# A change to a kernel

A Trainium2 kernel in Tile for eight cores. Each change is traced through the code before it is run; then its result is given, and at the end why.

## The inputs

From the reference program:

~~~python
D_MODEL = 1024
BATCH = 1
SEQ = 512
DEPTH = 2
N_A_LAYERS = DEPTH // 2
N_B_LAYERS = DEPTH - N_A_LAYERS
MEM_LEN = 256
MEM_HEADS = 4
MEM_HEAD_DIM = 64
MEM_W = MEM_HEADS * MEM_HEAD_DIM
MIX_W = D_MODEL
MAIN_W = MIX_W - MEM_W
GLA_HEADS = 4
GLA_DV = MAIN_W // GLA_HEADS
GLA_DK = GLA_DV // 2
GLA_RANK = 16
GLA_GATE_NORM = 16.0
GLA_CHUNK = 16
NSA_HEADS = 12
NSA_GROUPS = 4
NSA_HEAD_DIM = MAIN_W // NSA_HEADS
NSA_REP = NSA_HEADS // NSA_GROUPS
CMP_BLOCK = 32
CMP_STRIDE = 16
CMP_HIDDEN = 128
SEL_BLOCK = 64
SEL_TOPK = 16
WINDOW = 512
Q_BLOCK = 64
REL_BUCKETS = 32
REL_MAX_DIST = 128
FFN_DIM = 2816
CONV_WIDTH = 3
EPS = 1e-6
GLA_SIZES = (GLA_HEADS * GLA_DK, GLA_HEADS * GLA_DK, GLA_HEADS * GLA_DV, GLA_HEADS * GLA_DV, GLA_RANK, MEM_W)
GLA_IN = sum(GLA_SIZES)
NSA_SIZES = (NSA_HEADS * NSA_HEAD_DIM, NSA_HEADS * 3, MEM_W)
NSA_IN = sum(NSA_SIZES)
SHARED_KV_W = 6 * NSA_GROUPS * NSA_HEAD_DIM
kernel_name = 'hybrid_gla_nsa_yoco_trunk'
~~~

The reference program's inputs, by name, type and shape, before any split over the cores:

~~~text
x: bfloat16 [1, 512, 1024]
mem: bfloat16 [1, 256, 1024]
norm_mix: bfloat16 [2, 1024]
norm_mem: bfloat16 [2, 1024]
w_mem_kv: bfloat16 [2, 1024, 512]
w_out: bfloat16 [2, 1024, 1024]
norm_ffn: bfloat16 [2, 1024]
w_up: bfloat16 [2, 1024, 5632]
conv_w: bfloat16 [2, 3, 5632]
conv_b: bfloat16 [2, 5632]
w_down: bfloat16 [2, 2816, 1024]
gla_w_in: bfloat16 [1, 1024, 2576]
gla_w_gate_up: bfloat16 [1, 16, 384]
gla_b_gate: bfloat16 [1, 384]
gla_out_norm: bfloat16 [1, 192]
nsa_w_in: bfloat16 [1, 1024, 1060]
kv_norm: bfloat16 [1024]
w_kv_shared: bfloat16 [1024, 1536]
cmp_pos: bfloat16 [2, 32, 64]
cmp_w1: bfloat16 [2, 2048, 128]
cmp_b1: bfloat16 [2, 128]
cmp_w2: bfloat16 [2, 128, 64]
cmp_b2: bfloat16 [2, 64]
rel_bias: bfloat16 [32, 12]
final_norm: bfloat16 [1024]
~~~

## The kernel

This version passes the check below. Parts that the changes do not touch are left out, as marked.

~~~python
import math
import numpy as np
import ml_dtypes
import concourse.bass as bass
import concourse.tile as tile
from concourse import mybir
BF = mybir.dt.bfloat16
F32 = mybir.dt.float32
F32R = mybir.dt.float32r
I32 = mybir.dt.int32
ACT = mybir.ActivationFunctionType
ALU = mybir.AluOpType
AX = mybir.AxisListType
G8 = [list(range(8))]
EPS = 1e-6
NEG = -1e30
def input_shard_spec():
    return {}
def _bucket(d):
    d = np.maximum(d, 0)
    large = 16 + (
        np.log(np.maximum(d, 1).astype(np.float32) / np.float32(16))
        / np.float32(math.log(128 / 16))
        * np.float32(16)
    ).astype(np.int32)
    large = np.minimum(large, 31)
    return np.where(d < 16, d, large)
def kernel(tc, ins, outs):
# ... lines 29 to 39 left out
    CI, CJ, CM, CO = 0, 128, 256, 320
# ... lines 41 to 57 left out
    toe_d = nc.dram_tensor("toe_scratch", [3, 1024], BF)
# ... lines 59 to 62 left out
    with contextlib.ExitStack() as es:
        W = es.enter_context(tc.sbuf_pool(name="wts", bufs=1))
        A = es.enter_context(tc.sbuf_pool(name="acts", bufs=1))
        PS = es.enter_context(tc.psum_pool(name="ps", bufs=4))
        cur = {}
        def open_pool(name):
            st = contextlib.ExitStack()
            cur["p"] = st.enter_context(tc.sbuf_pool(name=name, bufs=1, reuse_waits="tile"))
            cur["st"] = st
        def close_pool():
            cur["st"].close()
        class _Stage:
            def tile(self, *a, **k):
                return cur["p"].tile(*a, **k)
        L = _Stage()
        def psum(shape, dt=F32, tag="ps", bufs=None):
            kw = {} if bufs is None else {"bufs": bufs}
            return PS.tile(shape, dt, name="psb", tag=tag, **kw)
        def mm(o, l, r, start=True, stop=True):
            nc.tensor.matmul(o, l, r, start=start, stop=stop)
        VD = BF
        VP = BF
        VM = BF
        open_pool("l0")
        ENG = mybir.EngineType
        man = contextlib.ExitStack()
        man.enter_context(tc.manual_schedule(engines={ENG.PE, ENG.DVE, ENG.Activation, ENG.SP}))
        D = nc.sync.dma_start
        DA = nc.scalar.dma_start
        DG = nc.gpsimd.dma_start
        def kview(ap):
            return ap.rearrange("(k p) m -> p k m", p=128)
        xt = [L.tile([128, 1024], BF, name=f"xt{i}") for i in range(4)]
        for i in range(2):
            D(out=xt[i][:], in_=ins["x"][0, i * 128 : (i + 1) * 128, :])
        cst = W.tile([128, 448], BF, name="cst")
# ... lines 99 to 104 left out
        gv = W.tile([64, 128], BF, name="gv")
# ... lines 106 to 110 left out
        wgl = W.tile([128, 8, 656], BF, name="wgl")
# ... lines 112 to 115 left out
        gup = W.tile([112, 96], BF, name="gup")
        DA(out=gup[96:112, :], in_=ins["gla_w_gate_up"][0, :, bass.ds(hd * 96, 96)])
        vec = W.tile([32, 384], BF, name="vec")
        warm = W.tile([128, 512], BF, name="warm")
# ... lines 120 to 124 left out
        memt = [L.tile([128, 1024], BF, name=f"memt{i}") for i in range(2)]
# ... lines 126 to 128 left out
        wmem = W.tile([128, 8, 256], BF, name="wmem")
# ... lines 130 to 133 left out
        flg = W.tile([128, 4], F32, name="flg")
# ... lines 135 to 143 left out
        xr = L.tile([128, 4, 128], BF, name="xr")
        DG(out=xr[:], in_=ins["x"][0].rearrange("(t p) f -> p t f", p=128)[:, :, bass.ds(pid * 128, 128)])
        tbl = W.tile([33, 3], BF, name="tbl")
        nc.vector.memset(tbl[:], NEG)
        DG(out=tbl[0:32, :], in_=ins["rel_bias"][:, bass.ds(hd * 3, 3)])
        oht = W.tile([33, 1024], BF, name="oht")
        DG(out=oht[:], in_=oh_d[:, :])
        wo = [W.tile([128, 4, 2, 128], BF, name=f"wo{l}") for l in range(2)]
        wup = [W.tile([128, 8, 2, 352], BF, name=f"wup{l}") for l in range(2)]
        wdn = [W.tile([128, 3, 1024], BF, name=f"wdn{l}") for l in range(2)]
        def load_layer(l):
            wol = ins["w_out"][l][:, bass.ds(pid * 128, 128)]
            D(out=wo[l][:, :, 0, :], in_=wol[0:768, :].rearrange("(h p) m -> p h m", p=192)[0:128])
            D(out=wo[l][0:64, :, 1, :], in_=wol[0:768, :].rearrange("(h p) m -> p h m", p=192)[128:192])
            D(out=wo[l][64:128, :, 1, :], in_=wol[768:1024, :].rearrange("(h p) m -> p h m", p=64))
            for a in range(2):
                D(out=wup[l][:, :, a, :], in_=kview(ins["w_up"][l][:, bass.ds(pid * 352 + a * 2816, 352)]))
            D(out=wdn[l][:, 0:2, :], in_=kview(ins["w_down"][l][bass.ds(pid * 352, 256), :]))
            D(out=wdn[l][0:96, 2, :], in_=ins["w_down"][l][bass.ds(pid * 352 + 256, 96), :])
        load_layer(0)
        wqa = W.tile([128, 8, 128], BF, name="wqa")
        wqb = W.tile([128, 8, 128], BF, name="wqb")
        wck = W.tile([128, 8, 128], BF, name="wck")
        wvg = W.tile([128, 8, 73], BF, name="wvg")
        w1 = W.tile([128, 16, 128], BF, name="w1")
        w2 = W.tile([128, 64], BF, name="w2")
        posr = W.tile([32, 64], BF, name="posr")
# ... lines 171 to 182 left out
        def gate(*ts):
            for t_ in ts:
                nc.vector.memset(t_, 0)
        MIX, MEM, FFN, KVN = 0, 16, 32, 48
        epst = W.tile([128, 2], F32, name="epst")
        nc.vector.memset(epst[:, 0:1], 1024 * EPS)
        nc.vector.memset(epst[:, 1:2], 192 * EPS)
        mhalf = W.tile([128, 2], F32, name="mhalf")
        nc.gpsimd.memset(mhalf[:], -0.5)
        onesf = W.tile([96, 512], F32, name="onesf")
        nc.gpsimd.memset(onesf[:], 1.0)
        AT = L.tile([128, 2, 128], VD, name="AT")
        nc.gpsimd.memset(AT[:], 0.0)
        identf = W.tile([128, 128], F32, name="identf")
        nc.gpsimd.tensor_copy(identf[:], ident)
        def row_of(rc, name, bufs=2):
            prb = psum([128, 256], tag="po", bufs=2)
            for t in range(2):
                mm(prb[:, t * 128 : (t + 1) * 128], rc[:, t : t + 1].broadcast_to([128, 128]), identf[:])
            rb = A.tile([128, 256], F32, name=name, tag=name, bufs=bufs)
            nc.vector.tensor_copy(rb[:], prb[:])
            return rb
        def rstd(st, name, bufs=2, row=True):
            xs_ = L.tile([128, 2], F32, name="rs_x", tag="rs_x", bufs=2)
            nc.vector.tensor_reduce(xs_[:], st.rearrange("p s t -> p t s"), AX.X, ALU.add)
            rc = A.tile([128, 2], F32, name=name + "c", tag=name + "c", bufs=bufs)
            xe_ = L.tile([128, 2], F32, name="rs_e", tag="rs_e", bufs=2)
            nc.vector.tensor_scalar(xe_[:], xs_[:], 1024 * EPS, None, ALU.add)
            nc.gpsimd.tensor_tensor(rc[:], xe_[:], mhalf[:], ALU.pow)
            return (row_of(rc[:], name, bufs) if row else None), rc
        xT = [A.tile([128, 8, 130], F32, name=f"xT{i}", tag=f"hT{i}") for i in range(2)]
        xT = [x_[:].bitcast(BF)[:, :, 0:256] for x_ in xT]
        def keep_warm(src, n):
            pw_ = psum([128, 512], tag="po", bufs=2)
            for _ in range(n):
                mm(pw_[:, 0 : src.shape[-1]], src[:, 0:128], src)
        def transpose_in(src, dst, rrs=range(4), on_act=False):
            for rr in rrs:
                pt = psum([128, 2, 256], BF, tag="pt", bufs=2)
                for q in range(2):
                    r = rr * 2 + q
                    for i in range(2):
                        nc.tensor.transpose(pt[:, q, i * 128 : (i + 1) * 128], src[i][:, r * 128 : (r + 1) * 128], ident)
                if rr % 2 == 0 and not on_act:
                    nc.vector.tensor_copy(dst[:, rr * 2 : rr * 2 + 2, :], pt[:])
                else:
                    nc.scalar.copy(dst[:, rr * 2 : rr * 2 + 2, :], pt[:])
        xsq = L.tile([128, 4], F32, name="xsq")
        xjd = L.tile([128, 1024], BF, name="xjd")
        xja = L.tile([128, 1024], BF, name="xja")
        def sumsq_dve(src, dst):
            nc.vector.scalar_tensor_tensor(xjd[:], src, 1.0, src, ALU.mult, ALU.mult, accum_out=dst)
        def sumsq_act(src, dst):
            nc.scalar.activation(xja[:], src, ACT.Square, accum_out=dst)
        def fold(dst, gcol, c=None, e=None):
            if c is None:
                (e or nc.vector).tensor_scalar(dst, dst, gcol, None, ALU.mult)
            else:
                (e or nc.vector).tensor_scalar(dst, dst, gcol, c, ALU.mult, ALU.mult)
        def gmix(r):
            return gT[:, MIX + r : MIX + r + 1]
        def projT(w, h, M, tag="ps"):
            p_ = psum([128, 256], tag=tag)
            for r in range(8):
                mm(p_[0:M, :], w(r), h[:, r, :], r == 0, r == 7)
            return p_
        def act_rsqrt(x, n, out):
            t_ = L.tile([128, n], F32, name="ar_t", tag="ar_t", bufs=2)
            nc.scalar.activation(t_[:], x, ACT.Ln, bias=epst[:, 0:1])
            nc.scalar.activation(out, t_[:], ACT.Exp, scale=-0.5)
        keep_warm(warm[:], 14)
        gfc = W.tile([128, 1], F32, name="gfc")
        gT = W.tile([128, 64], F32, name="gT")
# ... lines 256 to 269 left out
        rcx4 = L.tile([128, 4], F32, name="rcx4")
# ... lines 271 to 275 left out
        rbx = [row_of(rcx[i], f"rb{i}") for i in range(2)]
        klr.append(projT(lambda r: wgl[:, r, 0:112], xT[1], 112))
        lrT = L.tile([112, 512], BF, name="lrT")
        kT0 = L.tile([96, 512], F32, name="kT0")
# ... lines 280 to 284 left out
        vT = W.tile([128, 3, 21], F32, name="vT")
        vT0 = W.tile([128, 2, 2], F32, name="vT0")
# ... lines 287 to 293 left out
        az = L.tile([96, 512], F32, name="az")
        nc.scalar.activation(az[:], zT[:], ACT.Abs, bias=bg)
        mz = L.tile([96, 512], F32, name="mz")
# ... lines 297 to 301 left out
        la = L.tile([96, 512], F32, name="la")
        nc.vector.tensor_tensor(la[:], mz[:], az[:], ALU.subtract)
        Bc = L.tile([96, 512], F32, name="Bc")
        nc.vector.tensor_tensor_scan(Bc[:], onesf[:], la[:], 0.0, ALU.mult, ALU.add)
        vtok = L.tile([128, 4, 192], VD, name="vtok")
        def vproj(t):
            pvv = psum([128, 192])
            for r in range(8):
                mm(pvv[:], xT[t // 2][:, r, (t % 2) * 128 : (t % 2 + 1) * 128], wgl[:, r, 272:464], r == 0, r == 7)
            nc.scalar.mul(vtok[:, t, :], pvv[:], rcx4[:, t : t + 1])
        mT = L.tile([128, 8, 256], BF, name="mT")
        msq = L.tile([128, 2], F32, name="msq")
        rcm = L.tile([128, 2], F32, name="rcm")
# ... lines 315 to 321 left out
        GM = ((0, 128), (128, 64))
        pgt = []
        for c0, M in GM:
            pgt.append(projT(lambda r: wgl[:, r, 464 + c0 : 464 + c0 + M], xT[1], M))
        Bp = L.tile([96, 1], F32, name="Bp", tag="Bp")
        nc.vector.tensor_scalar(Bp[:], Bc[:, 255:256], 1.0 / 16, None, ALU.mult)
        Bo = Bc[:, 256:512].rearrange("p (c t) -> p c t", c=4)
        mid = L.tile([96, 4], F32, name="mid", tag="mid")
        nc.vector.tensor_copy(mid[:], Bo[:, :, 31])
        dl = L.tile([96, 4, 64], F32, name="dl", tag="dl")
        nc.vector.tensor_tensor(dl[:], Bo, mid[:].unsqueeze(2).broadcast_to([96, 4, 64]), ALU.subtract)
        ad = L.tile([96, 4], F32, name="ad", tag="ad")
        nc.vector.tensor_tensor(ad[:, 0:1], mid[:, 0:1], Bc[:, 255:256], ALU.subtract)
        nc.vector.tensor_tensor(ad[:, 1:4], mid[:, 1:4], mid[:, 0:3], ALU.subtract)
        gg, eg = [], []
        for mi, (c0, M) in enumerate(GM):
            gg.append(L.tile([128, 256], F32, name="gg", tag="gg", bufs=2))
            eg.append(L.tile([128, 256], F32, name="eg", tag="eg", bufs=2))
        ko = L.tile([96, 256], F32, name="ko", tag="ko")
        ep = L.tile([96, 256], F32, name="ep", tag="ep")
        en = L.tile([96, 256], F32, name="en", tag="en")
# ... lines 343 to 346 left out
        ae = L.tile([96, 4], F32, name="ae")
        nc.scalar.activation(ae[:], ad[:], ACT.Exp, scale=1.0 / 16)
        sumsq_act(memt[1][:], msq[:, 1:2])
        kd = L.tile([96, 256], VD, name="kd")
        qd = L.tile([96, 256], VD, name="qd")
        kob = L.tile([96, 256], VD, name="kob", tag="kob")
        qs = L.tile([96, 256], F32, name="qs")
# ... lines 354 to 358 left out
        wmql = W.tile([128, 8, 64], BF, name="wmql")
        wkl = W.tile([128, 8, 2, 64], BF, name="wkl")
        def fold_hilo(w, g, lo):
            tw = L.tile([128, 8, 64], F32, name="tmpw", tag="tmpw", bufs=2)
            nc.gpsimd.tensor_tensor(tw[:], w, g.unsqueeze(2).broadcast_to([128, 8, 64]), ALU.mult)
            nc.gpsimd.tensor_copy(w, tw[:])
            nc.gpsimd.tensor_tensor(lo, tw[:], w, ALU.subtract)
# ... lines 366 to 379 left out
        ktok = L.tile([128, 4, 96], VD, name="ktok")
        nc.vector.tensor_copy(ktok[:], ptk[:])
        for mi, (c0, M) in enumerate(GM):
# ... lines 383 to 391 left out
        S0 = L.tile([96, 192], F32, name="S0")
        nc.vector.tensor_scalar(S0[:], sp[:], ae[:, 0:1], None, ALU.mult)
        T = [L.tile([96, 192], F32, name=f"T{c}") for c in range(3)]
        Sb = [L.tile([96, 192], VD, name=f"Sb{c}") for c in range(4)]
# ... lines 396 to 405 left out
        Ac = L.tile([64, 4, 64], F32, name="Ac", tag="Ac")
# ... lines 407 to 411 left out
        sumsq_dve(memt[0][:], msq[:, 0:1])
        pmq = psum([64, 256])
        for r in range(8):
            mm(pmq[:], wgl[:, r, 208:272], xT[1][:, r, :], r == 0, False)
            mm(pmq[:], wmql[:, r, :], xT[1][:, r, :], False, r == 7)
        go = L.tile([128, 2, 256], F32, name="go")
        for mi, (c0, M) in enumerate(GM):
            nc.scalar.activation(eg[mi][0:M, :], gg[mi][0:M, :], ACT.Abs)
            nc.scalar.activation(eg[mi][0:M, :], eg[mi][0:M, :], ACT.Exp, scale=-1.0)
            nc.scalar.activation(eg[mi][0:M, :], eg[mi][0:M, :], ACT.Ln, bias=1.0)
            nc.vector.scalar_tensor_tensor(eg[mi][0:M, :], gg[mi][0:M, :], 0.0, eg[mi][0:M, :], ALU.min, ALU.subtract)
            nc.scalar.activation(eg[mi][0:M, :], eg[mi][0:M, :], ACT.Exp)
        act_rsqrt(msq[:], 2, rcm[:])
        mqT = L.tile([64, 256], VM, name="mqT")
        nc.vector.scalar_tensor_tensor(mqT[:], pmq[:], 0.125, rbx[1][0:64, :], ALU.mult, ALU.mult)
        po = [psum([128, 256], tag="po", bufs=2) for _ in range(2)]
        sq = L.tile([128, 2, 256], BF, name="sq", tag="sqg")
        mine0 = [L.tile([128, 256], BF, name=f"mine0{a}") for a in range(2)]
        for mi, (c0, M) in enumerate(GM):
            for t in range(2):
                mm(po[mi][0:M, t * 128 : (t + 1) * 128], vtok[:, 2 + t, c0 : c0 + M], AT[:, t, :], True, False)
                for c in (2 * t, 2 * t + 1):
                    mm(po[mi][0:M, c * 64 : (c + 1) * 64], Sb[c][:, c0 : c0 + M], qd[:, c * 64 : (c + 1) * 64], False, c % 2 == 1)
            nc.scalar.activation(sq[0:M, mi, :], po[mi][0:M, :], ACT.Square)
        for mi, (c0, M) in enumerate(GM):
            og = L.tile([128, 1], F32, name="og", tag="og", bufs=2)
            nc.vector.tensor_scalar(og[0:M, :], vT0[0:M, mi, 1:2], math.sqrt(192.0), None, ALU.mult)
            nc.vector.scalar_tensor_tensor(go[0:M, mi, :], gg[mi][0:M, :], og[0:M, :], eg[mi][0:M, :], ALU.mult, ALU.mult)
        for mi, (c0, M) in enumerate(GM):
            nc.vector.tensor_tensor(go[0:M, mi, :], po[mi][0:M, :], go[0:M, mi, :], ALU.mult)
        pkm = psum([128, 256])
        for r in range(8):
            mm(pkm[:], wmem[:, r, 0:128], mT[:, r, :], r == 0, False)
            mm(pkm[:], wkl[:, r], mT[:, r, :], False, r == 7)
        pss = psum([128, 256])
        for mi, (c0, M) in enumerate(GM):
            mm(pss[:], ones[0:M, :], sq[0:M, mi, :], mi == 0, mi == 1)
        rbm = row_of(rcm[:], "rbm", 1)
        rsg = L.tile([128, 256], F32, name="rsg", tag="rsg")
        nc.scalar.activation(rsg[:], pss[:], ACT.Ln, bias=epst[:, 1:2])
        nc.scalar.activation(rsg[:], rsg[:], ACT.Exp, scale=-0.5)
        kmT = [A.tile([64, 256], VM, name=f"kmT{l}") for l in range(2)]
        nc.vector.tensor_tensor(kmT[0][:], pkm[0:64, :], rbm[0:64, :], ALU.mult)
        vm = A.tile([128, 2, 128], BF, name="vm")
        def vmem(t):
            pvm = psum([128, 128])
            for r in range(8):
                mm(pvm[:], mT[:, r, t * 128 : (t + 1) * 128], wmem[:, r, 128:256], r == 0, r == 7)
            nc.scalar.mul(vm[:, t, :], pvm[:], rcm[:, t : t + 1])
        vmem(0)
        PTm = L.tile([128, 2, 256], BF, name="PTm", tag="PTm")
        ss, nms, pes, sms = [], [], [], []
        for t in range(2):
            s = psum([128, 256], tag="po", bufs=2)
            mm(s[:], mqT[:, t * 128 : (t + 1) * 128], kmT[0][:])
            ss.append(s)
        nc.vector.tensor_tensor(mine0[0][:], go[:, 0, :], rsg[:], ALU.mult)
        for t in range(2):
            nms.append(L.tile([128, 1], F32, name="nm", tag="nm", bufs=4))
            nc.vector.tensor_reduce(nms[t][:], ss[t][:], AX.X, ALU.max, negate=True)
            pes.append(L.tile([128, 256], BF, name="pe_", tag="pem", bufs=2))
            sms.append(L.tile([128, 1], F32, name="sm", tag="sm", bufs=4))
            nc.scalar.activation(pes[t][:], ss[t][:], ACT.Exp, bias=nms[t][:], accum_out=sms[t][:])
        vmem(1)
        nc.vector.tensor_tensor(mine0[1][0:64, :], go[0:64, 1, :], rsg[0:64, :], ALU.mult)
        ptr = psum([128, 2, 256], BF, tag="pt", bufs=2)
        for t in range(2):
            rc = L.tile([128, 1], F32, name="rc", tag="rc", bufs=4)
            nc.vector.reciprocal(rc[:], sms[t][:])
            pn = L.tile([128, 256], BF, name="pn", tag="pnm", bufs=2)
            nc.vector.tensor_scalar(pn[:], pes[t][:], rc[:], None, ALU.mult)
            for kb in range(2):
                nc.tensor.transpose(ptr[:, kb, t * 128 : (t + 1) * 128], pn[:, kb * 128 : (kb + 1) * 128], ident)
            if t == 0:
                nc.vector.tensor_tensor(kmT[1][:], pkm[64:128, :], rbm[64:128, :], ALU.mult)
        nc.vector.tensor_copy(PTm[:, 0, :], ptr[:, 0, :])
        nc.scalar.copy(PTm[:, 1, :], ptr[:, 1, :])
        om = psum([128, 256], tag="po", bufs=2)
        for kb in range(2):
            mm(om[64:128, :], vm[:, kb, 0:64], PTm[:, kb, :], kb == 0, kb == 1)
        nc.vector.tensor_copy(mine0[1][64:128, :], om[64:128, :])
        pg2 = psum([128, 32], BF)
        nc.tensor.transpose(pg2[:], gv[32:64, :], ident[32:64, 32:64])
        nc.vector.tensor_copy(gT[:, 32:64], pg2[:])
        pv = psum([128, 3, 32], BF)
# ... lines 497 to 500 left out
        resid = [A.tile([128, 256], F32, name=f"resid{h}", tag=f"res{h}", bufs=2) for h in range(2)]
# ... lines 502 to 506 left out
        def exchange(mine_ap, shape, name, stream, tag=None, bufs=1, a2a=False, pool=None, dt=BF):
            ev = (pool or A).tile(shape, dt, name=name, tag=tag or name, bufs=bufs)
            kw = dict(rearrange="R P S F -> S P R F") if a2a else dict(repeat="R p f -> S p R f")
            with tc.collective(replica_groups=G8, shared_outs=[ev[:]], sems=1, stream=stream) as cc:
                (rv,) = cc.sems
                inc = cc.remote_dma_broadcast_einops(ev[:], mine_ap, remote_sem=rv, **kw)
                cc.wait_inc(rv, inc, acquire=[ev[:]])
            return ev
        all0 = [exchange(mine0[a][:], [128, 8, 256], f"all0{a}", "mn"[a], pool=L) for a in range(2)]
        for r in range(8):
            fold(wup[0][:, r], gT[:, FFN + r : FFN + r + 1], 32.0)
        def fold_l1(r):
            gm = gT[:, MIX + 8 + r : MIX + 8 + r + 1]
            gk = gT[:, KVN + r : KVN + r + 1]
            fold(wqa[:, r], gm, 0.125)
            fold(wqb[:, r], gm, 0.125)
            fold(wck[:, r], gk, 32.0)
            fold(wvg[:, r, 0:64], gk, 32.0)
            fold(wvg[:, r, 64:73], gm)
        for r in range(2):
            fold_l1(r)
        dg = [W.tile([128, 9, 128], BF, name=f"dg{l}") for l in range(2)]
        def diags(l):
            for mt in range(3):
                for j in range(3):
                    nc.scalar.mul(dg[l][:, mt * 3 + j, :], ident, vT[:, mt, l * 6 + j * 2 : l * 6 + j * 2 + 1])
        diags(0)
        X = W.tile([128, 544], BF, name="Xc")
# ... lines 535 to 538 left out
        nc.vector.tensor_copy(X[64:128, 511:543], ppos[0:64, :])
        def wout_half_pieces(pw, l, evs, h, start, stop):
            n = 0
            for a in range(2):
                v = evs[a].rearrange("p (g z) f -> p g z f", z=2)
                for g in range(4):
                    mm(pw, wo[l][:, g, a, :], v[:, g, h], start and n == 0, stop and n == 7)
                    n += 1
        def residual_step(psum_in, h, name, outname, last=False, defer=False):
            hf = L.tile([128, 130], F32, name="hb", tag="hb", bufs=2)
            hb = hf[:].bitcast(BF)
            hq = L.tile([128, 256], BF, name="hq", tag="hq", bufs=2)
            if last:
                new = L.tile([128, 256], F32, name="hl", tag="hl", bufs=2)
                nc.vector.tensor_tensor(new[:], psum_in, resid[h][:], ALU.add)
                nc.scalar.activation(hq[:], new[:], ACT.Square)
                nc.vector.tensor_scalar(hb[:, 0:256], new[:], gfc[:, 0:1], 32.0, ALU.mult, ALU.mult)
            else:
                nc.vector.tensor_tensor(hb[:, 0:256], psum_in, resid[h][:], ALU.add)
                nc.scalar.activation(hq[:], hb[:, 0:256], ACT.Square)
            def finish():
                pst = psum([128, 2], tag="po", bufs=2)
                for t in range(2):
                    mm(pst[:, t : t + 1], hq[:, t * 128 : (t + 1) * 128], ones[:, 0:1])
                nc.vector.tensor_copy(hf[:, 128:130], pst[:])
                ho = exchange(hf[:], [128, 8, 130], f"{outname}{h}", f"g{h}", f"hT{h}", dt=F32)
                if not last:
                    new = A.tile([128, 256], F32, name=name, tag=f"res{h}", bufs=2)
                    nc.vector.tensor_tensor(new[:], psum_in, resid[h][:], ALU.add)
                    resid[h] = new
                return ho[:].bitcast(BF)[:, :, 0:256], ho[:, :, 128:130]
            return finish if defer else finish()
        MT = ((0, 128), (128, 128), (256, 96))
        us = {}
        for mt in range(3):
            for a in range(2):
                us[mt, a] = W.tile([128, 514], BF, name=f"u{mt}{a}")
                nc.gpsimd.memset(us[mt, a][:, 0:2], 0)
        def ffn(l, hin, outname, hooks, last_set, KW=22):
# ... lines 578 to 581 left out
            acts = [L.tile([128, 3, 256], BF, name=f"acts{h}", tag=f"acts{h}") for h in range(2)]
            parts = [L.tile([128, 8, 256], BF, name=f"part{h}", tag=f"part{h}") for h in range(2)]
            def up(h, mt, aa=(0, 1)):
                c0, M = MT[mt]
                for a in aa:
                    pu = psum([128, 256])
                    for r in range(8):
                        mm(pu[0:M, :], wup[l][:, r, a, c0 : c0 + M], hts[h][:, r, :], r == 0, r == 7)
                    pus[h, mt, a] = pu
            def ev(h, mt):
                M = MT[mt][1]
                o = 2 + 256 * h
                for a in (0, 1):
                    nc.vector.tensor_tensor(us[mt, a][0:M, o : o + 256], pus[h, mt, a][0:M, :], rbs[h][0:M, :], ALU.mult)
                c2 = L.tile([128, 256], F32, name="c2", tag="c2", bufs=3)
                nc.scalar.activation(
                    c2[0:M, :], us[mt, 1][0:M, o : o + 256], ACT.Identity, bias=vT[0:M, mt, 13 + l * 2 : 14 + l * 2], scale=wc(mt, 2)
                )
                c2s[h, mt] = c2
            def wc(mt, j):
                M = MT[mt][1]
                return vT[0:M, mt, l * 6 + j * 2 + 1 : l * 6 + j * 2 + 2]
            def conv(h, mt):
                M = MT[mt][1]
                o = 2 + 256 * h
                p_ = psum([128, 256], tag="po", bufs=2)
                for j in range(3):
                    mm(p_[0:M, :], dg[l][0:M, mt * 3 + j, 0:M], us[mt, 0][0:M, o - 2 + j : o + 254 + j], j == 0, j == 2)
                sl_ = L.tile([128, 256], BF, name="sl", tag="sl", bufs=3)
                nc.scalar.activation(sl_[0:M, :], p_[0:M, :], ACT.Silu, bias=vT[0:M, mt, 12 + l * 2 : 13 + l * 2])
                sls[h, mt] = sl_
            def cb(h, mt):
                M = MT[mt][1]
                o = 2 + 256 * h
                u = us[mt, 1]
                c1 = L.tile([128, 256], F32, name="c1", tag="c1", bufs=2)
                nc.vector.scalar_tensor_tensor(c1[0:M, :], u[0:M, o - 1 : o + 255], wc(mt, 1), c2s[h, mt][0:M, :], ALU.mult, ALU.add)
                h_ = L.tile([128, 256], BF, name="hc", tag="hc", bufs=2)
                nc.vector.scalar_tensor_tensor(h_[0:M, :], u[0:M, o - 2 : o + 254], wc(mt, 0), c1[0:M, :], ALU.mult, ALU.add)
                nc.vector.tensor_tensor(acts[h][0:M, mt, :], sls[h, mt][0:M, :], h_[0:M, :], ALU.mult)
            def dmm(h, pd, s2, mts):
                for q in range(2):
                    sb = s2 * 2 + q
                    for mt in mts:
                        M = MT[mt][1]
                        mm(pd[:, q, :], wdn[l][0:M, mt, sb * 128 : (sb + 1) * 128], acts[h][0:M, mt, :], mt == 0 and (q == 0 or len(mts) == 3), mt == 2 and (q == 1 or len(mts) == 3))
            def dev(h, pd, s2, on_dve):
                dst = parts[h][:, s2 * 2 : s2 * 2 + 2, :]
                if on_dve:
                    nc.vector.tensor_copy(dst, pd[:])
                else:
                    nc.scalar.copy(dst, pd[:])
            def send(h):
                return exchange(parts[h][:], [128, 8, 256], f"rs{l}{h}", f"r{h}", f"rs{h}", a2a=True, pool=L)
            def fin(h, evx):
                pa = psum([128, 256], tag="po", bufs=2)
                for sb in range(8):
                    mm(pa[:], ident, evx[:, sb, :], sb == 0, sb == 7)
                return residual_step(pa[:], h, f"hf{l}{h}", outname, last=l == 1, defer=True)
# ... lines 641 to 696 left out
        tabs = W.tile([3, 1024], BF, name="tabs")
# ... lines 698 to 702 left out
        NB = 512
        Brev = W.tile([128, 3, NB], BF, name="Brev", tag="wgl")
        toe_ap = toe_d[:, :]
        D(out=Brev[:], in_=bass.AP(toe_ap.tensor, toe_ap.offset, [[1, 128], [1024, 3], [1, NB]]))
        Bcmp = W.tile([128, 3, 640], BF, name="Bcmp", tag="wmem")
# ... lines 708 to 710 left out
        )
        keep_warm(warm[:, 0:256], 8)
        pws = [psum([128, 256]) for h in range(2)]
        for h in range(2):
            wout_half_pieces(pws[h][:], 0, [e_[:] for e_ in all0], h, True, True)
        hT = []
        for h in range(2):
            keep_warm(warm[:, 0:256], 6)
            hT.append(residual_step(pws[h][:], h, f"ha0{h}", "hTa"))
        diags(1)
        keep_warm(warm[:, 0:256], 14)
        nc.scalar.preload_act_table_set("silu_and_others")
        close_pool()
        open_pool("f0")
        NLE = "exp_and_others"
        def load_ffn1():
            gate(wo[1][0:1, 0, 0, 0:1], wo[1][0:1, 0, 1, 0:1], wo[1][64:65, 0, 1, 0:1])
            gate(wup[1][0:1, 0, 0, 0:1], wup[1][0:1, 0, 1, 0:1], wdn[1][0:1, 0, 0:1], wdn[1][0:1, 2, 0:1])
            load_layer(1)
# ... lines 730 to 740 left out
        kT = L.tile([128, 512], BF, name="kT1")
        qT = L.tile([128, 2, 512], BF, name="qT1")
        vt = L.tile([128, 4, 64], BF, name="vt1")
        gl = L.tile([128, 4, 9], F32, name="gl")
        glv = gl[:].rearrange("p t (r k) -> p t r k", k=3)
        gmain = L.tile([128, 4, 3], F32, name="gmain")
        oT01 = [L.tile([128, 256], BF, name=f"oT01{h}") for h in range(2)]
        oT2 = [L.tile([64, 256], BF, name=f"oT2{h}") for h in range(2)]
        mineC = L.tile([128, 2, 256], BF, name="mineC")
        pnc = [L.tile([128, 3, 32], BF, name=f"pnc{t}") for t in range(2)]
        for t in range(2):
            nc.gpsimd.memset(pnc[t][:], 0)
        chb = L.tile([128, 32], BF, name="chb", tag="chb")
        nc.gpsimd.memset(chb[:], 0)
        def pk(h):
            return projT(lambda r: wck[:, r, :], hts1[h], 128)
        def pk_ev(h, pck):
            hs = slice(h * 256, h * 256 + 256)
            nc.vector.tensor_tensor(kT[64:128, hs], pck[64:128, :], rb1[h][64:128, :], ALU.mult)
            nc.scalar.copy(kT[0:64, hs], kT[64:128, hs])
            nc.vector.tensor_tensor(X[0:64, hs], pck[0:64, :], rb1[h][0:64, :], ALU.mult)
            if h == 0:
                nc.scalar.copy(X[64:128, 0:255], X[0:64, 1:256])
            else:
                nc.scalar.copy(X[64:128, 255:511], X[0:64, 256:512])
        def pq_(h):
            p_ = psum([128, 2, 256])
            for a, w_ in enumerate((wqa, wqb)):
                for r in range(8):
                    mm(p_[:, a, :], w_[:, r, :], hts1[h][:, r, :], r == 0, r == 7)
            return p_
        def pq_ev(h, p_):
            hs = slice(h * 256, h * 256 + 256)
            nc.vector.tensor_tensor(qT[:, :, hs], p_[:], rb1[h][:].unsqueeze(1).broadcast_to([128, 2, 256]), ALU.mult)
        def pv_(h):
            p_ = psum([128, 2, 73], tag="po", bufs=2)
            for t in range(2):
                for r in range(8):
                    mm(p_[:, t, :], hts1[h][:, r, t * 128 : (t + 1) * 128], wvg[:, r, :], r == 0, r == 7)
            return p_
        def pv_ev(h, p_):
            ts_ = slice(2 * h, 2 * h + 2)
            for t in range(2):
                nc.scalar.mul(gl[:, 2 * h + t, :], p_[:, t, 64:73], rc1[h][:, t : t + 1])
            nc.scalar.activation(gl[:, ts_], gl[:, ts_], ACT.Exp, scale=-1.0)
            for t in range(2):
                nc.scalar.mul(vt[:, 2 * h + t, :], p_[:, t, 0:64], rc1[h][:, t : t + 1])
            nc.vector.tensor_scalar(gl[:, ts_], gl[:, ts_], 1.0, None, ALU.add)
            nc.vector.reciprocal(gl[:, ts_], gl[:, ts_])
            gtmp = L.tile([128, 2, 3], F32, name="gtmp", tag="gtmp", bufs=2)
            nc.vector.tensor_scalar(gtmp[:], glv[:, ts_, :, 2], flg[:, 0:1], None, ALU.mult)
            nc.vector.scalar_tensor_tensor(gmain[:, ts_], glv[:, ts_, :, 1], flg[:, 1:2], gtmp[:], ALU.mult, ALU.add)
        pvs = {}
        class Unit:
            W = 0
            def S(u):
                u.s = psum([128, 512])
                u.scores(u.s)
            def mx(u):
                u.nm = L.tile([128, 1], F32, name="nm", tag="nm", bufs=6)
                nc.vector.tensor_reduce(u.nm[:], u.s[:, 0 : u.W], AX.X, ALU.max, negate=True)
            def ex(u):
                u.sm = L.tile([128, 1], F32, name="sm", tag="sm", bufs=6)
                u.pe = L.tile([128, 512], BF, name="pex", tag="pex", bufs=5)
                nc.scalar.activation(u.pe[:, 0 : u.W], u.s[:, 0 : u.W], ACT.Exp, bias=u.nm[:], accum_out=u.sm[:])
            def pn_(u):
                rc = L.tile([128, 1], F32, name="rc", tag="rc", bufs=4)
                nc.vector.reciprocal(rc[:], u.sm[:])
                u.pn = L.tile([128, 512], BF, name="pnx", tag="pnx", bufs=4)
                if u.gain is None:
                    nc.vector.tensor_scalar(u.pn[:, 0 : u.W], u.pe[:, 0 : u.W], rc[:], None, ALU.mult)
                else:
                    nc.vector.tensor_scalar(u.pn[:, 0 : u.W], u.pe[:, 0 : u.W], rc[:], u.gain, ALU.mult, ALU.mult)
            def T(u):
                u.pt = psum([128, 512], BF, tag="pt", bufs=2)
                for kb in range(u.W // 128):
                    nc.tensor.transpose(u.pt[:, kb * 128 : (kb + 1) * 128], u.pn[:, kb * 128 : (kb + 1) * 128], ident)
            def cp(u):
                u.PT = L.tile([128, 512], BF, name="PT", tag="PT", bufs=3)
                nc.scalar.copy(u.PT[:, 0 : u.W], u.pt[:, 0 : u.W])
        class Main(Unit):
            def __init__(u, r, qi):
                u.r, u.qi, u.W = r, qi, (qi + 1) * 128
                u.gain = gmain[:, qi, r : r + 1]
                u.pb = 64 * (r % 2)
            def scores(u, s_):
                r, qi, Wd, pb = u.r, u.qi, u.W, u.pb
                mm(s_[:, 0:Wd], qT[pb : pb + 64, r // 2, qi * 128 : (qi + 1) * 128], kT[pb : pb + 64, 0:Wd], True, False)
                mm(s_[:, 0:Wd], exch, Brev[:, r, (3 - qi) * 128 : (3 - qi) * 128 + Wd], False, True)
            def pv(u):
                if u.r != 1:
                    pvs[u.qi] = psum([128, 128], tag="po", bufs=2)
                p_ = u.p = pvs[u.qi]
                for kb in range(u.qi + 1):
                    mm(p_[u.pb : u.pb + 64, :], vt[:, kb, :], u.PT[:, kb * 128 : (kb + 1) * 128], kb == 0, kb == u.qi)
            def ev(u):
                h = u.qi // 2
                sl = slice((u.qi % 2) * 128, (u.qi % 2) * 128 + 128)
                if u.r == 1:
                    nc.scalar.copy(oT01[h][:, sl], u.p[:])
                elif u.r == 2:
                    nc.vector.tensor_copy(oT2[h][:, sl], u.p[0:64, :])
        class Mem(Unit):
            def __init__(u, t):
                u.t, u.W, u.gain = t, 256, None
            def scores(u, s_):
                mm(s_[:, 0:256], mq1[:, u.t * 128 : (u.t + 1) * 128], kmT[1][:])
            def pv(u):
                u.om = psum([128, 128], tag="po", bufs=2)
                for kb in range(2):
                    mm(u.om[64:128, :], vm[:, kb, 64:128], u.PT[:, kb * 128 : (kb + 1) * 128], kb == 0, kb == 1)
            def ev(u):
                nc.vector.tensor_copy(mineC[64:128, 1, u.t * 128 : (u.t + 1) * 128], u.om[64:128, :])
        class Cmp(Unit):
            def __init__(u, t):
                u.t = t
            def S(u):
                u.s = psum([128, 3, 32])
                for r in range(3):
                    mm(u.s[:, r, 0:31], qoc[:, r, u.t * 128 : (u.t + 1) * 128], kc2[:, 0, 0:31], True, False)
                    off = 159 - 128 * u.t
                    mm(u.s[:, r, 0:31], exch, Bcmp[:, r, off : off + 481 : 16], False, True)
            def mx(u):
                nm = L.tile([128, 3], F32, name="nmc", tag="nmc", bufs=2)
                nc.vector.tensor_reduce(nm[:], u.s[:, :, 0:31], AX.X, ALU.max)
                u.sc = L.tile([128, 3, 31], F32, name="scc", tag="scc", bufs=2)
                nc.vector.tensor_tensor(u.sc[:], u.s[:, :, 0:31], nm[:].unsqueeze(2).broadcast_to([128, 3, 31]), ALU.subtract)
            def ex(u):
                u.pe = L.tile([128, 3, 31], F32, name="pec", tag="pec", bufs=2)
                nc.scalar.activation(u.pe[:], u.sc[:], ACT.Exp)
            def pn_(u):
                sm = L.tile([128, 3], F32, name="smc", tag="smc", bufs=2)
                nc.vector.tensor_reduce(sm[:], u.pe[:], AX.X, ALU.add)
                rc = L.tile([128, 3], F32, name="rcc", tag="rcc", bufs=2)
                nc.vector.reciprocal(rc[:], sm[:])
                nc.vector.tensor_tensor(rc[:], rc[:], gown[:, u.t, :], ALU.mult)
                nc.vector.tensor_tensor(pnc[u.t][:, :, 0:31], u.pe[:], rc[:].unsqueeze(2).broadcast_to([128, 3, 31]), ALU.mult)
            def T(u):
                u.pt = psum([96, 128], BF, tag="pt", bufs=2)
                nc.tensor.transpose(u.pt[:], pnc[u.t][:].rearrange("p r i -> p (r i)"), ident)
            def cp(u):
                u.PT = L.tile([96, 128], BF, name="PTc", tag="PTc", bufs=2)
                nc.scalar.copy(u.PT[:], u.pt[:])
            def pv(u):
                u.po = [psum([128, 128], tag="po", bufs=2) for _ in range(2)]
                for r in range(3):
                    pb = 64 * (r % 2)
                    mm(u.po[r // 2][pb : pb + 64, :], vc3[32 * r : 32 * r + 32, :], u.PT[32 * r : 32 * r + 32, :])
            def ev(u):
                sl = slice(u.t * 128, (u.t + 1) * 128)
                nc.scalar.copy(mineC[:, 0, sl], u.po[0][:])
                nc.vector.tensor_copy(mineC[0:64, 1, sl], u.po[1][0:64, :])
        units = [Main(0, 0), Main(1, 0), Main(0, 1), Main(1, 1), Main(2, 0), Main(2, 1)]
        units += [Main(r, qi) for qi in (2, 3) for r in range(2)]
        units += [Mem(0), Mem(1), Main(2, 2), Cmp(0), Cmp(1), Main(2, 3)]
        LAG = (("mx", 1), ("S", 0), ("ex", 1), ("pn_", 3), ("T", 3), ("ev", 5), ("cp", 4), ("pv", 4))
        def step(k):
            for nm_, lag in LAG:
                if 0 <= k - lag < len(units):
                    getattr(units[k - lag], nm_)()
        gown = L.tile([128, 2, 3], F32, name="gown")
        gtm2 = L.tile([128, 2, 3], F32, name="gtm2", tag="gtm2")
        qoc = L.tile([64, 3, 256], BF, name="qoc")
        mq1 = L.tile([64, 256], VM, name="mq1")
        b1 = L.tile([128, 1], F32, name="b1", tag="b1")
        ch = L.tile([128, 31], F32, name="ch", tag="ch")
        ce = L.tile([128, 31], F32, name="ce", tag="ce")
        cmine = L.tile([64, 32], BF, name="cmine")
        kc2 = L.tile([64, 2, 32], BF, name="kc2")
        vrep = L.tile([64, 3, 32], BF, name="vrep")
        vc3 = L.tile([96, 64], BF, name="vc3")
        ex = {}
        def cmlp1():
            pc = psum([128, 33], tag="po", bufs=2)
            for m_ in range(16):
                mm(pc[:], w1[:, m_, :], X[:, 2 * m_ : 2 * m_ + 513 : 16], m_ == 0, m_ == 15)
            nc.vector.tensor_scalar(b1[:], pc[:, 32:33], vT[:, 0, 18:19], None, ALU.add)
            nc.vector.tensor_scalar(ch[:], pc[:, 0:31], b1[:], None, ALU.add)
            nc.scalar.activation(ce[:], ch[:], ACT.Exp, scale=-1.0)
        def cmlp2():
            nc.vector.tensor_scalar(ce[:], ce[:], 1.0, None, ALU.add)
            nc.vector.reciprocal(ce[:], ce[:])
            nc.vector.tensor_tensor(chb[:, 0:31], ch[:], ce[:], ALU.mult)
        def cmlp3():
            pc2 = psum([64, 32], tag="po", bufs=2)
            mm(pc2[:], w2[:], chb[:])
            nc.vector.tensor_scalar(cmine[:], pc2[:], vT[0:64, 0, 19:20], None, ALU.add)
            ex["call"] = exchange(cmine[:], [64, 8, 32], "call", "c", pool=L)
        own_s = bass.ds(z * 256, 256)
        def own():
            nc.vector.tensor_copy(mq1[:], qT[64:128, 1, own_s])
            nc.scalar.copy(qoc[:, 0, :], qT[0:64, 0, own_s])
            nc.gpsimd.tensor_scalar(gtm2[:], glv[:, 2:4, :, 0], flg[:, 0:1], None, ALU.mult)
            nc.gpsimd.tensor_scalar(gown[:], glv[:, 0:2, :, 0], flg[:, 1:2], None, ALU.mult)
            nc.gpsimd.tensor_tensor(gown[:], gown[:], gtm2[:], ALU.add)
            for t in range(2):
                nc.gpsimd.tensor_scalar(gown[:, t, :], gown[:, t, :], flg[:, 2 + t : 3 + t], None, ALU.mult)
        def own2():
            nc.scalar.copy(qoc[:, 2, :], qT[0:64, 1, own_s])
            nc.vector.tensor_copy(qoc[:, 1, :], qT[64:128, 0, own_s])
        def cprep():
            nc.vector.tensor_copy(kc2[:], ex["call"][:, bass.ds(hd * 2, 2), :])
            nc.vector.tensor_copy(vrep[:], kc2[:, 1, :].unsqueeze(1).broadcast_to([64, 3, 32]))
            pvc = psum([96, 64], BF, tag="pt", bufs=2)
            nc.tensor.transpose(pvc[:], vrep[:].rearrange("p r i -> p (r i)"), ident[0:64, 0:64])
            nc.vector.tensor_copy(vc3[:], pvc[:])
        def ex01(h):
            ex["a", h] = exchange(oT01[h][:], [128, 8, 256], f"e01{h}", "mo"[h], pool=L)
        def ex2(h):
            ex["b", h] = exchange(oT2[h][:], [64, 8, 256], f"e2{h}", "np"[h], pool=L)
        def exC():
            ex["c"] = exchange(mineC[:].rearrange("p a f -> p (a f)"), [128, 8, 512], "eC", "q", pool=L)
        p0 = pk(0)
# ... lines 954 to 973 left out
        hooks = {5: cmlp2, 6: cmlp3, 7: own, 8: own2, 9: lambda: ex01(0), 10: lambda: ex2(0), 12: cprep, 14: lambda: ex01(1), 19: exC}
        for k in range(5, len(units) + 5):
            step(k)
            if k in hooks:
                hooks[k]()
        ex2(1)
        for r in range(8):
            fold(wup[1][:, r], gT[:, FFN + 8 + r : FFN + 8 + r + 1], 32.0)
        nc.scalar.preload_act_table_set("silu_and_others")
        keep_warm(warm[:, 0:256], 8)
        hT = []
        pws = [psum([128, 256]) for h in range(2)]
        for h in range(2):
            for s_ in range(8):
                mm(pws[h][:], wo[1][:, s_ // 2, 0, :], ex["a", h][:, s_, :], s_ == 0, False)
        for s_ in range(8):
            mm(pws[0][:], wo[1][0:64, s_ // 2, 1, :], ex["b", 0][:, s_, :], False, False)
        eC = ex["c"]
        for h in range(2):
            wout_half_pieces(pws[h][:], 1, [eC[:, :, a * 256 : a * 256 + 256] for a in range(2)], h, False, h == 0)
            if h == 1:
                for s_ in range(8):
                    mm(pws[1][:], wo[1][0:64, s_ // 2, 1, :], ex["b", 1][:, s_, :], False, s_ == 7)
        for h in range(2):
            keep_warm(warm[:, 0:256], 6)
            hT.append(residual_step(pws[h][:], h, f"ha1{h}", "hTc"))
        keep_warm(warm[:, 0:256], 12)
        close_pool()
        open_pool("f1")
        h0, fin1, kw = ffn(1, hT, "hTd", (nop, nop, nop), None)
        d1 = fin1()
        rcf = [rstd(h0[1], "rcf0", 1, row=False)[1]]
        kw(6)
        h1 = d1()
        for h in range(2):
# ... lines 1009 to 1011 left out
            for t in range(2):
# ... lines 1013 to 1015 left out
                fo = L.tile([128, 1024], BF, name="fo", tag="fo", bufs=4)
# ... lines 1017 to 1025 left out
~~~

## The check

Each version is built for the chip and then run in the instruction-level simulator with its race detector on. The run must end, and the outputs must be finite and agree with the reference within bounds. A version can fail by a data race, a semaphore race, a deadlock, NaN or inf, wrong values, a read of memory that it has not written, or a refusal by the build. The simulator fills memory that was never written with NaN and refuses most reads of bytes that still belong to an earlier tile. Tile gives a tile its slot at its first write; tiles of one tag take their slots in the order in which the code first writes them, while other ready work may be reordered; a deadlock over slots is found when the kernel is built.

## Change 1, to the kernel above

~~~diff
--- before.py
+++ after.py
@@ -415,15 +415,18 @@
             mm(pmq[:], wgl[:, r, 208:272], xT[1][:, r, :], r == 0, False)
             mm(pmq[:], wmql[:, r, :], xT[1][:, r, :], False, r == 7)
         go = L.tile([128, 2, 256], F32, name="go")
-        for mi, (c0, M) in enumerate(GM):
-            nc.scalar.activation(eg[mi][0:M, :], gg[mi][0:M, :], ACT.Abs)
-            nc.scalar.activation(eg[mi][0:M, :], eg[mi][0:M, :], ACT.Exp, scale=-1.0)
+        def eg_a(mi, M):
+            nc.vector.scalar_tensor_tensor(eg[mi][0:M, :], gg[mi][0:M, :], -1.0, gg[mi][0:M, :], ALU.mult, ALU.min)
+            nc.scalar.activation(eg[mi][0:M, :], eg[mi][0:M, :], ACT.Exp)
             nc.scalar.activation(eg[mi][0:M, :], eg[mi][0:M, :], ACT.Ln, bias=1.0)
+        def eg_b(mi, M):
             nc.vector.scalar_tensor_tensor(eg[mi][0:M, :], gg[mi][0:M, :], 0.0, eg[mi][0:M, :], ALU.min, ALU.subtract)
             nc.scalar.activation(eg[mi][0:M, :], eg[mi][0:M, :], ACT.Exp)
+        mqT = L.tile([64, 256], VM, name="mqT")
+        eg_a(0, 128)
+        nc.vector.scalar_tensor_tensor(mqT[:], pmq[:], 0.125, rbx[1][0:64, :], ALU.mult, ALU.mult)
         act_rsqrt(msq[:], 2, rcm[:])
-        mqT = L.tile([64, 256], VM, name="mqT")
-        nc.vector.scalar_tensor_tensor(mqT[:], pmq[:], 0.125, rbx[1][0:64, :], ALU.mult, ALU.mult)
+        eg_b(0, 128)
         po = [psum([128, 256], tag="po", bufs=2) for _ in range(2)]
         sq = L.tile([128, 2, 256], BF, name="sq", tag="sqg")
         mine0 = [L.tile([128, 256], BF, name=f"mine0{a}") for a in range(2)]
@@ -433,25 +436,27 @@
                 for c in (2 * t, 2 * t + 1):
                     mm(po[mi][0:M, c * 64 : (c + 1) * 64], Sb[c][:, c0 : c0 + M], qd[:, c * 64 : (c + 1) * 64], False, c % 2 == 1)
             nc.scalar.activation(sq[0:M, mi, :], po[mi][0:M, :], ACT.Square)
-        for mi, (c0, M) in enumerate(GM):
+        eg_a(1, 64)
+        eg_b(1, 64)
+        def go_(mi, M):
             og = L.tile([128, 1], F32, name="og", tag="og", bufs=2)
             nc.vector.tensor_scalar(og[0:M, :], vT0[0:M, mi, 1:2], math.sqrt(192.0), None, ALU.mult)
             nc.vector.scalar_tensor_tensor(go[0:M, mi, :], gg[mi][0:M, :], og[0:M, :], eg[mi][0:M, :], ALU.mult, ALU.mult)
-        for mi, (c0, M) in enumerate(GM):
             nc.vector.tensor_tensor(go[0:M, mi, :], po[mi][0:M, :], go[0:M, mi, :], ALU.mult)
         pkm = psum([128, 256])
         for r in range(8):
             mm(pkm[:], wmem[:, r, 0:128], mT[:, r, :], r == 0, False)
             mm(pkm[:], wkl[:, r], mT[:, r, :], False, r == 7)
+        rbm = row_of(rcm[:], "rbm", 1)
         pss = psum([128, 256])
         for mi, (c0, M) in enumerate(GM):
             mm(pss[:], ones[0:M, :], sq[0:M, mi, :], mi == 0, mi == 1)
-        rbm = row_of(rcm[:], "rbm", 1)
+        kmT = [A.tile([64, 256], VM, name=f"kmT{l}") for l in range(2)]
+        nc.vector.tensor_tensor(kmT[0][:], pkm[0:64, :], rbm[0:64, :], ALU.mult)
+        go_(0, 128)
         rsg = L.tile([128, 256], F32, name="rsg", tag="rsg")
         nc.scalar.activation(rsg[:], pss[:], ACT.Ln, bias=epst[:, 1:2])
         nc.scalar.activation(rsg[:], rsg[:], ACT.Exp, scale=-0.5)
-        kmT = [A.tile([64, 256], VM, name=f"kmT{l}") for l in range(2)]
-        nc.vector.tensor_tensor(kmT[0][:], pkm[0:64, :], rbm[0:64, :], ALU.mult)
         vm = A.tile([128, 2, 128], BF, name="vm")
         def vmem(t):
             pvm = psum([128, 128])
@@ -465,14 +470,16 @@
             s = psum([128, 256], tag="po", bufs=2)
             mm(s[:], mqT[:, t * 128 : (t + 1) * 128], kmT[0][:])
             ss.append(s)
-        nc.vector.tensor_tensor(mine0[0][:], go[:, 0, :], rsg[:], ALU.mult)
         for t in range(2):
             nms.append(L.tile([128, 1], F32, name="nm", tag="nm", bufs=4))
             nc.vector.tensor_reduce(nms[t][:], ss[t][:], AX.X, ALU.max, negate=True)
             pes.append(L.tile([128, 256], BF, name="pe_", tag="pem", bufs=2))
             sms.append(L.tile([128, 1], F32, name="sm", tag="sm", bufs=4))
             nc.scalar.activation(pes[t][:], ss[t][:], ACT.Exp, bias=nms[t][:], accum_out=sms[t][:])
+            if t == 0:
+                nc.vector.tensor_tensor(mine0[0][:], go[:, 0, :], rsg[:], ALU.mult)
         vmem(1)
+        go_(1, 64)
         nc.vector.tensor_tensor(mine0[1][0:64, :], go[0:64, 1, :], rsg[0:64, :], ALU.mult)
         ptr = psum([128, 2, 256], BF, tag="pt", bufs=2)
         for t in range(2):
@@ -711,12 +718,14 @@
         )
         keep_warm(warm[:, 0:256], 8)
         pws = [psum([128, 256]) for h in range(2)]
-        for h in range(2):
-            wout_half_pieces(pws[h][:], 0, [e_[:] for e_ in all0], h, True, True)
         hT = []
-        for h in range(2):
-            keep_warm(warm[:, 0:256], 6)
-            hT.append(residual_step(pws[h][:], h, f"ha0{h}", "hTa"))
+        wout_half_pieces(pws[0][:], 0, [e_[:] for e_ in all0], 0, True, True)
+        f0 = residual_step(pws[0][:], 0, "ha00", "hTa", defer=True)
+        wout_half_pieces(pws[1][:], 0, [e_[:] for e_ in all0], 1, True, True)
+        hT.append(f0())
+        f1 = residual_step(pws[1][:], 1, "ha01", "hTa", defer=True)
+        keep_warm(warm[:, 0:256], 6)
+        hT.append(f1())
         diags(1)
         keep_warm(warm[:, 0:256], 14)
         nc.scalar.preload_act_table_set("silu_and_others")
@@ -892,8 +901,8 @@
                 nc.vector.tensor_copy(mineC[0:64, 1, sl], u.po[1][0:64, :])
         units = [Main(0, 0), Main(1, 0), Main(0, 1), Main(1, 1), Main(2, 0), Main(2, 1)]
         units += [Main(r, qi) for qi in (2, 3) for r in range(2)]
-        units += [Mem(0), Mem(1), Main(2, 2), Cmp(0), Cmp(1), Main(2, 3)]
-        LAG = (("mx", 1), ("S", 0), ("ex", 1), ("pn_", 3), ("T", 3), ("ev", 5), ("cp", 4), ("pv", 4))
+        units += [Mem(0), Cmp(0), Cmp(1), Mem(1), Main(2, 2), Main(2, 3)]
+        LAG = (("mx", 2), ("S", 0), ("ex", 2), ("pn_", 3), ("cp", 5), ("T", 4), ("ev", 7), ("pv", 6))
         def step(k):
             for nm_, lag in LAG:
                 if 0 <= k - lag < len(units):
@@ -971,8 +980,8 @@
         step(4)
         pv_ev(1, v1)
         cmlp1()
-        hooks = {5: cmlp2, 6: cmlp3, 7: own, 8: own2, 9: lambda: ex01(0), 10: lambda: ex2(0), 12: cprep, 14: lambda: ex01(1), 19: exC}
-        for k in range(5, len(units) + 5):
+        hooks = {5: cmlp2, 6: cmlp3, 7: own, 8: own2, 10: lambda: [ex01(0), cprep()], 12: lambda: ex2(0), 16: lambda: ex01(1), 20: exC}
+        for k in range(5, len(units) + 7):
             step(k)
             if k in hooks:
                 hooks[k]()
@@ -983,20 +992,21 @@
         keep_warm(warm[:, 0:256], 8)
         hT = []
         pws = [psum([128, 256]) for h in range(2)]
+        eC = [ex["c"][:, :, a * 256 : a * 256 + 256] for a in range(2)]
         for h in range(2):
             for s_ in range(8):
                 mm(pws[h][:], wo[1][:, s_ // 2, 0, :], ex["a", h][:, s_, :], s_ == 0, False)
         for s_ in range(8):
             mm(pws[0][:], wo[1][0:64, s_ // 2, 1, :], ex["b", 0][:, s_, :], False, False)
-        eC = ex["c"]
-        for h in range(2):
-            wout_half_pieces(pws[h][:], 1, [eC[:, :, a * 256 : a * 256 + 256] for a in range(2)], h, False, h == 0)
-            if h == 1:
-                for s_ in range(8):
-                    mm(pws[1][:], wo[1][0:64, s_ // 2, 1, :], ex["b", 1][:, s_, :], False, s_ == 7)
-        for h in range(2):
-            keep_warm(warm[:, 0:256], 6)
-            hT.append(residual_step(pws[h][:], h, f"ha1{h}", "hTc"))
+        wout_half_pieces(pws[0][:], 1, eC, 0, False, True)
+        f0 = residual_step(pws[0][:], 0, "ha10", "hTc", defer=True)
+        wout_half_pieces(pws[1][:], 1, eC, 1, False, False)
+        hT.append(f0())
+        for s_ in range(8):
+            mm(pws[1][:], wo[1][0:64, s_ // 2, 1, :], ex["b", 1][:, s_, :], False, s_ == 7)
+        f1 = residual_step(pws[1][:], 1, "ha11", "hTc", defer=True)
+        keep_warm(warm[:, 0:256], 6)
+        hT.append(f1())
         keep_warm(warm[:, 0:256], 12)
         close_pool()
         open_pool("f1")
~~~

### Trace

1. The hunks in order.
   - Hunk 1: the gate loop becomes `eg_a`/`eg_b`. `mqT` moves up between them. This touches `eg`, `gg` and `pmq`.
   - Hunk 2: `og`, `go` and the multiply by `po` go into `go_`. `row_of(rcm[:], "rbm", 1)` and `kmT[0]` move before `go_(0, 128)`. This touches PSUM tag `po` (2 slots) and tag `ps` (4).
   - Hunk 3: `mine0[0]` moves after the first softmax exp, and `go_(1, 64)` moves after `vmem(1)`.
   - Hunk 4: layer 0's residual steps are deferred and interleaved. This touches `pws`, `pst` (tag `po`), `hb` and `hq`.
   - Hunk 5: the unit order and `LAG` change. This touches tags `ps`, `po`, `pt`, `pex`, `pnx` and `PT`.
   - Hunk 6: the hooks move, and the loop runs to `len(units) + 7`.
   - Hunk 7: layer 1's output projection is split around the deferred steps, and `eC` becomes a list of views.

2. Hunk 1, values. The new first line computes `(gg * -1.0) min gg`, which is -|gg|. Exp follows without a scale, and then Ln with bias 1.0. The old code took Abs and then Exp with scale -1.0, so the values are the same. The operands are SBUF F32 on DVE, both starting at partition 0. `eg_b` takes min(gg, 0) minus that log and then Exp, as before.
   `eg[0]` is written by `eg_a(0, 128)` before `eg_b(0, 128)` reads it. `eg[1]` is written in `eg_a(1, 64)` before `eg_b(1, 64)`. `mqT` reads `pmq`, whose last matmul `r == 7` is above it. The hunk is sound.

3. Hunk 2, slots of tag `po`. The quoted line is `po = [psum([128, 256], tag="po", bufs=2) for _ in range(2)]`. Both tiles are first written by the PE loop over `GM`, so `po[0]` and `po[1]` fill both slots.
   Their readers are the Square on ACT and, inside `go_`, `nc.vector.tensor_tensor(go[0:M, mi, :], po[mi][0:M, :], go[0:M, mi, :], ALU.mult)` on DVE. Each slot is free only after that DVE multiply.

4. Which tile of tag `po` comes next? `pkm` and `pss` use tag `ps`. `row_of` opens with `prb = psum([128, 256], tag="po", bufs=2)` and writes it with two PE matmuls. `prb` is therefore the third tile and needs a slot given back by `go_(0, 128)` or `go_(1, 64)`.
   In the old text, both multiplies by `po` stood above `row_of(rcm[:], "rbm", 1)`. In the new text, both calls stand below it.

5. Is the DVE multiply able to run before `prb` is written? The context line is `man.enter_context(tc.manual_schedule(engines={ENG.PE, ENG.DVE, ENG.Activation, ENG.SP}))`, which puts PE and DVE on the written order. The DVE stream from there is:
   - (a) `nc.vector.tensor_copy(rb[:], prb[:])` inside `row_of`;
   - (b) `nc.vector.tensor_tensor(kmT[0][:], pkm[0:64, :], rbm[0:64, :], ALU.mult)`;
   - (c) the three instructions of `go_(0, 128)`, the last reading `po[0]`.

   Instruction (a) needs PE's `prb` matmuls. Those need a free slot of tag `po`, and the first slot to be freed is freed by (c). Instruction (c) stands behind (a) on DVE. The chain is (a) → `prb` → (c) → (a), a closed cycle.

6. Can anything open the cycle?
   - A third slot: the call passes `bufs=2`. Tags `ps` (4), `po` (2) and `pt` (2) already make eight tiles of one bank each. The Trainium skill's page on PSUM gives 8 banks of 2 KiB per partition, so no bank is spare.
   - The scheduler hoisting (c): DVE is named in the manual set, and the Trainium skill describes VectorE's queue as strict FIFO, so the chip does not hoist it either.
   - An earlier end to `po[0]`: `go_` is its last reader, and the release depends on all accessors.
   - The end of `man`: no printed line closes it before this point. Lines are left out, but the one printed statement about it opens it for the whole block.

   The cycle stands, and it does not depend on timing.

7. Hunk 3, same tag. After `prb`, the next tiles are `ss[0]` and `ss[1]`. `prb` would replace `po[0]`, and `ss[0]` would need `po[1]`'s slot or `prb`'s. With `prb` freed by its copy, `ss[0]` could take that slot, and `ss[1]` would then need the slot of `po[1]`, freed only by `go_(1, 64)`.
   On DVE, `tensor_reduce(nms[1][:], ss[1][:], ...)` is written before `go_(1, 64)`. PE's matmul into `ss[1]` waits for `go_(1, 64)`, and that waits behind the reduce of `ss[1]`. This is a second cycle of the same form, independent of the first.

8. Hunk 4. `f0` holds a closure over `pws[0]`. In `finish`, `pst` takes a slot of `po` and is copied out at once. `hb` and `hq` have two buffers for two calls. Both `pws` are tag `ps`, two of four. The `resid[h]` update still follows `exchange`. No fault appears here.

9. Hunk 5, lags by hand. At step k the order is mx(k-2), S(k), ex(k-2), pn_(k-3), cp(k-5), T(k-4), ev(k-7), pv(k-6).
   - `ps`: S(k) finds tiles k-1 and k-2 live, so three of four slots are used.
   - `pt`: cp(k-5) precedes T(k-4), so one or two slots are live.
   - `pex`: written at lag 2 and read at lag 3, against 5 slots. `pnx`: written at 3, read at 4, against 4. `PT`: written at 5, read at 6, against 3.
   - `po`, at the `Cmp` units: Cmp(0) is index 11. Its `pv` at k=17 takes two tiles, just after `ev` of Mem(0), index 10. At k=18, `ev` of Cmp(0) precedes `pv` of Cmp(1). At k=19 the same holds for Mem(1).

   These hold for the printed steps. Lines 954 to 973, which place steps 0 to 4, are left out.

10. Hunk 6.
    - Cmp(0) scores run at k=11, and `cprep` at k=10 writes `kc2` and `vc3` before them. `own` at 7 and `own2` at 8 write `qoc`.
    - `ex01(0)` at 10 follows `ev` of index 3 at k=10. `ex2(0)` at 12 follows index 5. `ex01(1)` at 16 follows index 9. `exC` at 20 follows Mem(1), index 13.
    - The last unit, index 15, has `ev` at k=22, which `range(5, 23)` includes.

    All reads have a writer before them.

11. Hunk 7. `pws[1]` receives `ex["a", 1]` with start at `s_ == 0`, then `eC` without stop, and then `ex["b", 1]` with stop at 7. The sum is the same. `f0()` runs between parts and uses tag `po`, not the bank of `pws[1]`. `f1` is made only after the last matmul. This hunk closes.

12. Weighing. The cycle at `row_of(rcm[:], "rbm", 1)` is met on every schedule that keeps the written order, before any value exists. The one at `ss[1]` is of the same kind and comes later. The remaining hunks show no fault in the printed lines. The only doubt is whether the manual schedule lets DVE move `go_` ahead of the copy of `prb`, which the name and the engine set speak against. The forecast is a deadlock over the slots of tag `po`, found at the build.

Verdict before the run: it deadlocks (chance of passing: 7 in 100).

### Result

The version deadlocked.

~~~text
concourse.bass_interp.DeadlockException: Deadlock detected!
Tile psb_668 (needed by I-669, InstMatmult from kernel.py::82) is waiting for a slot of tag 'po' of pool 'ps' (bufs=2); all of that tag's slots are held by psb_627, psb_628.
If the tiles on a line above must be live at the same time, raise bufs= for their tag or give some of them another tag.
Core 0, ins I-670, InstMatmult from kernel.py::82 deadlocked waiting for instruction I-669, InstMatmult from kernel.py::82 to start in instruction I-670
Core 0, ins I-672, InstTensorCopy from kernel.py::203 deadlocked waiting for instruction I-669, InstMatmult from kernel.py::82 to complete in instruction I-672
Core 0, ins I-672, InstTensorCopy from kernel.py::203 deadlocked waiting for instruction I-670, InstMatmult from kernel.py::82 to complete in instruction I-672
Core 0, ins I-674, InstMatmult from kernel.py::82 deadlocked waiting for instruction I-670, InstMatmult from kernel.py::82 to start in instruction I-674
Core 0, ins I-678, InstTensorTensor from kernel.py::455 deadlocked waiting for instruction I-672, InstTensorCopy from kernel.py::203 to complete in instruction I-678
Core 0, ins I-680, InstTensorScalarPtr from kernel.py::443 deadlocked waiting for instruction I-678, InstTensorTensor from kernel.py::455 to start in instruction I-680
Core 0, ins I-681, InstTensorScalarPtr from kernel.py::444 deadlocked waiting for instruction I-680, InstTensorScalarPtr from kernel.py::443 to complete in instruction I-681
Core 0, ins I-682, InstTensorTensor from kernel.py::445 deadlocked waiting for instruction I-681, InstTensorScalarPtr from kernel.py::444 to complete in instruction I-682
Core 0, ins I-684, InstActivation from kernel.py::458 deadlocked waiting for instruction I-6
~~~

## Trying a fix

Steps 4 and 5 found it: psb_668 is `prb`, psb_627 and psb_628 are the `po` pair, I-672 is the copy at line 203, I-678 is `kmT[0]`, and I-682 is the multiply in `go_`. Step 7 gives the second cycle. Moving the pair to tag `ps` cures both.

~~~diff
--- before.py
+++ after.py
@@ -428,5 +428,5 @@
         act_rsqrt(msq[:], 2, rcm[:])
         eg_b(0, 128)
-        po = [psum([128, 256], tag="po", bufs=2) for _ in range(2)]
+        po = [psum([128, 256]) for _ in range(2)]
         sq = L.tile([128, 2, 256], BF, name="sq", tag="sqg")
         mine0 = [L.tile([128, 256], BF, name=f"mine0{a}") for a in range(2)]
~~~

Tag `po` now serves `prb` and the two `ss` tiles, each with prompt readers. Tag `ps` holds the pair, `pkm` and `pss`: four of four. `vmem(0)` takes the slot freed by `go_(0, 128)` or by the Ln of `pss`; neither needs later PE work. `vmem(1)` fits beside `po[1]` and `pkm`. The remaining risk is a slot shortage in left-out lines 954 to 973, where scores now stay live for one more step beside projections. Chance of passing: 76 in 100.

The patched version passed the check.

The run confirms that the pair fits in tag `ps` for the check; the patched version was not run on a chip. The patch cures the cycle at `prb` and keeps the new order. "The second cycle" is false: the Exp of `ss[0]` frees a slot for `ss[1]`. The pair now holds two `ps` slots, so `vmem(0)` waits for one. Moving both `go_` calls above `row_of` would also open the cycle at `prb`, but it would take back part of the new order, and it was not run.

## Why change 1 failed

The message and the code give the rule: a slot returns only after its tile's last reader, here written behind an instruction on the same engine that needs the next tile of the tag. In the kernel before the change, both multiplies by `po` stood above `row_of(rcm[:], "rbm", 1)`, so DVE gave both slots back before it reached the copy of `prb`.

On a chip. The build stops while the instructions are being ordered, so no program exists and nothing reaches a chip.

The trace in hindsight. The forecast was right, and steps 4 and 5 decided it.

Step 9's "one or two slots are live" for `pt` is true, but its count omits `cprep`, whose `pvc` also uses `pt`. At k=10, `step(10)` runs first: T of index 6 leaves one tile live, and `pvc` makes two, copied out before `step(11)`. The bound of two holds.

Step 7's second cycle, which step 12 repeats, is false. The message speaks of all slots of a tag being held, so any free slot serves. The reduce and the Exp of `ss[0]`, both written before the reduce of `ss[1]`, give the slot of `ss[0]` back, and `ss[1]` can take it without `go_(1, 64)`. The passing run cannot test this, because the patched version moves the pair out of tag `po`.

Step 12's doubt about DVE reordering is settled by I-680 waiting on I-678 to start. Step 9 left steps 0 to 4 open on left-out lines; the patched version, which keeps the new `LAG`, passed.

To carry over. When the last read of a two-slot PSUM tile is moved later under a manual schedule, list the next tiles of that tag and check that no earlier instruction on the reader's engine waits for one of them, unless another slot of the tag comes free for it without that read.
